# Transposing the merged branch output by VectorE block transposes and a DRAM round trip for the first three output chunks, in place of TensorE transposes

A Trainium2 kernel in raw Bass, reviewed for correctness before it was run.

## The reference

~~~python
import math
import jax, jax.numpy as jnp
from jax import lax
import numpy as np
D_MODEL = 2048
BATCH = 1
SEQ = 256
DEPTH = 1
EPS = 1e-6
CHUNK = 128
A_GROUPS = 8
A_WIDTH = 1024
A_GROUP_DIM = A_WIDTH // A_GROUPS
B_WIDTH = 1024
SHORT_CONV = 3
ATTN_HEADS = 8
ATTN_HEAD_DIM = 128
C_WIDTH = ATTN_HEADS * ATTN_HEAD_DIM
IDX_HEADS = 16
IDX_HEAD_DIM = 64
TOPK_MAX = 256
Q_BLOCK = 128
NUM_BUCKETS = 32
MAX_DISTANCE = 128
NEG_INF = -1e30
SECTION_SIZES = (
    A_WIDTH, A_WIDTH, A_WIDTH,
    B_WIDTH, B_WIDTH, B_WIDTH, B_WIDTH,
    C_WIDTH, C_WIDTH, C_WIDTH, C_WIDTH,
    IDX_HEADS * IDX_HEAD_DIM, IDX_HEAD_DIM, IDX_HEADS,
    D_MODEL, D_MODEL, D_MODEL,
)
IN_COLS = 18512
kernel_name = "hybrid_gated_sgu_shortconv_dsa"
def rmsnorm(x, g):
    xf = x.astype(jnp.float32)
    y = xf * lax.rsqrt(jnp.mean(xf * xf, axis=-1, keepdims=True) + EPS)
    return (y * g.astype(jnp.float32)).astype(x.dtype)
def t5_bucket(dist):
    n = jnp.maximum(dist, 0)
    max_exact = NUM_BUCKETS // 2
    nf = jnp.maximum(n, 1).astype(jnp.float32)
    large = max_exact + (jnp.log(nf / max_exact) / math.log(MAX_DISTANCE / max_exact)
                         * (NUM_BUCKETS - max_exact)).astype(jnp.int32)
    large = jnp.minimum(large, NUM_BUCKETS - 1)
    return jnp.where(n < max_exact, n, large)
def split_columns(p):
    outs = []
    off = 0
    for size in SECTION_SIZES:
        outs.append(p[..., off:off + size])
        off += size
    return outs
def spatial_gating(u, v, ws, bias):
    b_, L, _ = v.shape
    n_chunks = L // CHUNK
    mask = jnp.tril(jnp.ones((CHUNK, CHUNK), dtype=bool))
    ws = jnp.where(mask[None], ws, jnp.zeros_like(ws))
    v5 = v.reshape(b_, n_chunks, CHUNK, A_GROUPS, A_GROUP_DIM)
    mixed = jnp.einsum('gts,bnsgc->bntgc', ws, v5) + bias.T[None, None, :, :, None]
    return u * mixed.reshape(b_, L, A_WIDTH)
def short_gated_conv(gate_b, gate_c, x_in, conv_w):
    cx = gate_c * x_in
    conv = lax.conv_general_dilated(
        cx, conv_w[:, None, :].astype(cx.dtype), window_strides=(1,),
        padding=[(SHORT_CONV - 1, 0)], dimension_numbers=('NWC', 'WIO', 'NWC'),
        feature_group_count=B_WIDTH)
    return gate_b * conv
def dsa_attention(q, k, v, iq, ik, iw, rel_bias, topk):
    b_, L, _ = q.shape
    nb = L // Q_BLOCK
    qb_all = q.reshape(b_, nb, Q_BLOCK, ATTN_HEADS, ATTN_HEAD_DIM).swapaxes(0, 1)
    iq_all = iq.reshape(b_, nb, Q_BLOCK, IDX_HEADS, IDX_HEAD_DIM).swapaxes(0, 1)
    iw_all = (iw * (IDX_HEADS ** -0.5 * IDX_HEAD_DIM ** -0.5)).reshape(
        b_, nb, Q_BLOCK, IDX_HEADS).swapaxes(0, 1)
    k4 = k.reshape(b_, L, ATTN_HEADS, ATTN_HEAD_DIM)
    v4 = v.reshape(b_, L, ATTN_HEADS, ATTN_HEAD_DIM)
    key_pos = jnp.arange(L, dtype=jnp.int32)
    starts = jnp.arange(nb, dtype=jnp.int32) * Q_BLOCK
    scale = ATTN_HEAD_DIM ** -0.5
    gather = jax.vmap(lambda tb, ib: tb[ib])
    def block(args):
        qb, iqb, iwb, start = args
        qpos = start + jnp.arange(Q_BLOCK, dtype=jnp.int32)
        rel = jax.nn.relu(jnp.einsum('bqhd,bsd->bqsh', iqb, ik))
        score = jnp.einsum('bqsh,bqh->bqs', rel, iwb).astype(jnp.float32)
        causal = key_pos[None, None, :] <= qpos[None, :, None]
        score = jnp.where(causal, score, NEG_INF)
        _, idx = lax.top_k(score, topk)
        k_sel = gather(k4, idx)
        v_sel = gather(v4, idx)
        dist = qpos[None, :, None] - idx
        bias = rel_bias[t5_bucket(dist)].astype(jnp.float32)
        logits = jnp.einsum('bqhd,bqkhd->bqhk', qb, k_sel).astype(jnp.float32) * scale
        logits = logits + jnp.transpose(bias, (0, 1, 3, 2))
        logits = jnp.where((dist >= 0)[:, :, None, :], logits, NEG_INF)
        p = jax.nn.softmax(logits, axis=-1)
        return jnp.einsum('bqhk,bqkhd->bqhd', p.astype(v_sel.dtype), v_sel)
    out = lax.map(block, (qb_all, iq_all, iw_all, starts))
    return out.swapaxes(0, 1).reshape(b_, L, C_WIDTH)
def setup_inputs(seed: int = 0) -> dict:
    key = jax.random.key(seed)
    ks = jax.random.split(key, 14)
    f32 = jnp.float32
    nrm = lambda k, shape, s: jax.random.normal(k, shape, f32) * s
    return {
        "x": nrm(ks[0], (BATCH, SEQ, D_MODEL), 1.0),
        "norm_g": 1.0 + nrm(ks[1], (DEPTH, D_MODEL), 0.02),
        "w_in": nrm(ks[2], (DEPTH, D_MODEL, IN_COLS), D_MODEL ** -0.5),
        "a_ws": nrm(ks[3], (DEPTH, A_GROUPS, CHUNK, CHUNK), CHUNK ** -0.5),
        "a_b": 1.0 + nrm(ks[4], (DEPTH, A_GROUPS, CHUNK), 0.1),
        "b_conv": nrm(ks[5], (DEPTH, SHORT_CONV, B_WIDTH), SHORT_CONV ** -0.5),
        "p_a": nrm(ks[6], (DEPTH, A_WIDTH, D_MODEL), A_WIDTH ** -0.5),
        "p_b": nrm(ks[7], (DEPTH, B_WIDTH, D_MODEL), B_WIDTH ** -0.5),
        "p_c": nrm(ks[8], (DEPTH, C_WIDTH, D_MODEL), C_WIDTH ** -0.5),
        "w_o": nrm(ks[9], (DEPTH, D_MODEL, D_MODEL), D_MODEL ** -0.5),
        "rel_bias": nrm(ks[10], (NUM_BUCKETS, ATTN_HEADS), 0.5),
        "final_g": 1.0 + nrm(ks[11], (D_MODEL,), 0.02),
    }
def reference(x, norm_g, w_in, a_ws, a_b, b_conv, p_a, p_b, p_c, w_o, rel_bias, final_g):
    L = x.shape[1]
    topk = min(TOPK_MAX, L // 4)
    for l in range(DEPTH):
        h = rmsnorm(x, norm_g[l])
        proj = jnp.einsum('bsd,de->bse', h, w_in[l])
        (a_u, a_v, a_z, b_bg, b_cg, b_x, b_z, c_q, c_k, c_v, c_z,
         i_q, i_k, i_w, g_a, g_b, g_c) = split_columns(proj)
        y_a = spatial_gating(a_u, a_v, a_ws[l], a_b[l]) * jax.nn.silu(a_z)
        y_b = short_gated_conv(b_bg, b_cg, b_x, b_conv[l]) * jax.nn.silu(b_z)
        y_c = dsa_attention(c_q, c_k, c_v, i_q, i_k, i_w, rel_bias, topk) * jax.nn.silu(c_z)
        m = (jax.nn.sigmoid(g_a) * (y_a @ p_a[l])
             + jax.nn.sigmoid(g_b) * (y_b @ p_b[l])
             + jax.nn.sigmoid(g_c) * (y_c @ p_c[l]))
        x = x + m @ w_o[l]
    return rmsnorm(x, final_g)
_drawn_inputs = setup_inputs
def setup_inputs(seed=0):
    import zlib
    import numpy as np
    out = dict(_drawn_inputs(seed))
    spreads = {}
    factors = {'norm_g': 3.01, 'final_g': 8.444, 'a_b': 5.079, 'rel_bias': 4.338}
    for name, (base, spread) in spreads.items():
        noise = np.random.default_rng([zlib.crc32(name.encode()), seed]).standard_normal(out[name].shape)
        drawn = base * np.exp(spread * noise) if base else spread * noise
        out[name] = __import__('jax').numpy.asarray(drawn.astype(out[name].dtype))
    for name, factor in factors.items():
        out[name] = (out[name] * factor).astype(out[name].dtype)
    return out
~~~

## The kernel before

This version passed the check below.

Parts that the change does not touch are left out, as marked.

~~~python
from contextlib import ExitStack
import concourse.bass as bass
from concourse import mybir
F32 = mybir.dt.float32
F32R = mybir.dt.float32r
ACT = mybir.ActivationFunctionType
ALU = mybir.AluOpType
AX_X = mybir.AxisListType.X
P = 128
SEQ = 256
D = 2048
T = SEQ // P
KD = D // P
WIDTH = 1024
KW = WIDTH // P
HEADS = 8
IDX_HEADS = 16
IDX_DIM = 64
TOPK = 64
BUCKETS = 32
MAX_DISTANCE = 128
TAPS = 3
TURN = 32
QUARTERS = P // TURN
SKEW = 3 * P
EPS = 1e-6
NEG = -1e30
TAKEN = -3e38
SCALE = float(P) ** -0.5
WARM_UP = 14
PIECES = [(0, 256), (256, 512), (512, 1024), (1024, 1536), (1536, 2048)]
N = 512
RING = 4
KS = 2
SUB = KD // KS
SUBP = KW // KS
A_U, A_V, A_Z = 0, 1024, 2048
B_G, B_C, B_X, B_Z = 3072, 4096, 5120, 6144
C_Q, C_K, C_V, C_Z = 7168, 8192, 9216, 10240
I_Q, I_K = 11264, 12288
G_A, G_B, G_C = 12368, 14416, 16464
IKW = IDX_DIM + IDX_HEADS
# ... lines 43 to 53 left out
SUB5 = SUB4 + 4 * SUB
SUB6 = SUB5 + 8 * SUB
SUB7 = SUB6 + 8 * SUB
SUBP0 = SUB7 + 2 * SUB
SUBO = SUBP0 + 4 * 3 * SUBP
CH1, CH2, CH3, CH4, CH5, CH6, CH7, CHP, CHO = 0, 4, 12, 14, 18, 26, 34, 36, 48
Q, K, V, BG, BX, BZ = 0, 2, 4, 6, 8, 10
EARLY = 12
CZ, IQ, BC, AZ, YB, AU, AV, GB, GC, GA = 0, 2, 2, 2, 2, 4, 6, 6, 10, 14
KEEP = 18
def trunk(nc, x, norm_g, w_in, a_ws, a_b, b_conv, p_a, p_b, p_c, w_o, rel_bias, final_g,
          flip, buckets, out):
    table_dram = nc.dram_tensor("bias_table", (HEADS, SKEW), F32).ap()
    iq_away, prob_away, qk_away, cg_away = (nc.dram_tensor(f"{n}_away", (w, P, P), F32).ap()
                                            for n, w in (("iq", T), ("prob", 3), ("qk", 2 * T), ("cg", 2 * T)))
    yc_away, ya_away = (nc.dram_tensor(f"{n}_away", (T, KW, P, P), F32).ap() for n in ("yc", "ya"))
    rows = lambda w: w.rearrange("(k p) n -> p k n", p=P)
    w_in_v, w_o_v = rows(w_in[0]), rows(w_o[0])
    p_v = [rows(p_c[0]), rows(p_a[0]), rows(p_b[0])]
    x_v = x[0].rearrange("(t p) d -> p t d", p=P)
    out_v = out[0].rearrange("(t p) d -> p t d", p=P)
    with ExitStack() as ctx:
        def sb(name, shape, dt=F32):
            return ctx.enter_context(nc.sbuf_tensor(name, shape, dt))
        def sem(name):
            return ctx.enter_context(nc.semaphore(name))
        raw = sb("raw", [P, RING, KS * N])
        wh = sb("wh", [P, RING, KS * N], F32R)
        wl = sb("wl", [P, RING, KS * N], F32R)
        hh = sb("hh", [P, KD, SEQ], F32R)
        hl = sb("hl", [P, KD, SEQ], F32R)
        guard = nc.sbuf_tensor("early", [P, T, EARLY * N], F32)
        early = guard.__enter__()
# ... lines 87 to 89 left out
        keep = sb("keep", [P, T, KEEP * N])
        ws_t = sb("ws_t", [P, KW, P])
        ident = sb("ident", [P, P])
        flip_s = sb("flip_s", [P, P])
# ... lines 94 to 98 left out
        psum = ctx.enter_context(nc.psum_tensor("psum", [P, 8, N], F32))
        acc = [psum[:, t] for t in range(T)]
        bank = [psum[:, 2 + i] for i in range(6)]
        acc_p = [[psum[:, T * b + t] for t in range(T)] for b in range(3)]
        bank_m = [psum[:, 6 + i] for i in range(2)]
        def section(buf, slot, n=2):
            return buf[:, :, slot * N:(slot + n) * N]
        def chunk(buf, slot, t):
            return buf[:, t, bass.ds(slot * N, N)]
        def block(buf, slot, i):
            return buf[:, :, bass.ds(slot * N + i * P, P)]
        def blk(ap):
            return ap.rearrange("p (a c) -> p a c", c=P)
        def blocks(ap):
            return ap.rearrange("p t (j b) -> p t j b", b=TURN)
        def turned(ap):
            return ap.rearrange("p (t j b) -> p t j b", j=QUARTERS, b=TURN)
        def mirrored(ap):
            return turned(ap)[:, :, :, ::-1]
        def branch_pair(i):
            slot, first = ((CZ, 0), (AU, KW), (YB, 2 * KW))[i // 4]
            k = 2 * (i % 4)
            return first + k, keep[:, :, slot * N + k * P:slot * N + (k + 2) * P].rearrange("p t (k c) -> p k t c", c=P)
        x_s = section(keep, 4, 4)
        squared = section(keep, 0, 4)
        g_s = early[0:KD, 1, N:N + P]
        g_t = early[:, 1, 2 * N:2 * N + KD]
        one = early[:, 1, 3 * N:3 * N + 1]
        one_root = early[:, 1, 3 * N + 1:3 * N + 2]
        ikw_acc = psum[0:IKW, 2, 0:SEQ]
        row_acc = psum[0:IDX_DIM, 2, SEQ:]
        x_t = [psum[:, 2 + k // 2 % 6, k % 2 * SEQ:(k % 2 + 1) * SEQ] for k in range(KD)]
        diag = early[:, 1, 4 * N:4 * N + SEQ]
        ones = early[:, 1, 5 * N:5 * N + IDX_DIM]
        inv_row = early[0:IDX_DIM, 1, 6 * N:6 * N + SEQ]
# ... lines 134 to 145 left out
        iq_x = keep[:, 1, 5 * N:5 * N + SEQ]
        iq_t = blk(iq_x)
        mask = keep[:, 1, 6 * N:6 * N + 384]
        top8 = stats[:, 0:16].rearrange("p (b c) -> p b c", b=2)
        qk_b = keep[:, 1, 12 * N:13 * N]
        qk_x = keep[:, 1, 13 * N:14 * N]
        qk_t = blk(qk_x)
        logit = keep[:, 1, 14 * N:14 * N + 384]
        prob = keep[:, 1, 15 * N:15 * N + 384]
        prob_x = keep[:, 1, 16 * N:16 * N + 384]
        prob_t = blk(prob_x)
        prob_b = keep[:, 1, 17 * N:17 * N + 384]
        nmax, rowsum, rrow = stats[:, 16:18], stats[:, 18:20], stats[:, 20:22]
        cg_b = early[:, 1, 2 * N:3 * N]
        cg_x = early[:, 1, 3 * N:4 * N]
        cx, cb = cg_x[:, 0:SEQ], cg_x[:, SEQ:]
        conv_y = early[:, 0, 3 * N + SEQ:4 * N]
        wsg = early[:, 0, 2 * N:2 * N + P]
        merged = section(keep, 0, 1)
        part = section(keep, 1, 1)
        x_o = section(keep, 2, 4)
        fg_all = keep[:, 0, 10 * N:14 * N]
        y_out = section(keep, 14, 4)
        ssq = stats[:, 22:32].rearrange("p (t c) -> p t c", t=T)
        var, root, inv, tmp2 = stats[:, 32:34], stats[:, 34:36], stats[:, 36:38], stats[:, 38:40]
        rest, warm = stats[:, 40:42], stats[:, 42:43]
        x_loaded = [sem(f"x_loaded{i}") for i in range(len(PIECES))]
        g_loaded = sem("g_loaded")
        ident_ready, small_loaded = sem("ident_ready"), sem("small_loaded")
        raw_loaded = [sem(f"raw_loaded{s}") for s in range(RING)]
        high_split = sem("high_split")
        low_split = sem("low_split")
        sub_used = sem("sub_used")
        tile0_done = sem("tile0_done")
        evac = [sem(f"evac{t}") for t in range(T)]
# ... lines 181 to 192 left out
        silu_ready, gate_step = sem("silu_ready"), sem("gate_step")
        qk_turned, qk_landed, logit_done = sem("qk_turned"), sem("qk_landed"), sem("logit_done")
        soft_step, prob_ready, prob_turned, prob_landed = sem("soft_step"), sem("prob_ready"), sem("prob_turned"), sem("prob_landed")
        pv_done, yc_step = sem("pv_done"), sem("yc_step")
        rrow_ready, norm_prob = sem("rrow_ready"), sem("norm_prob")
        cg_turned, cg_landed = sem("cg_turned"), sem("cg_landed")
        conv_step = sem("conv_step")
        iq_spilled, qk_spilled, prob_spilled = sem("iq_spilled"), sem("qk_spilled"), sem("prob_spilled")
        cg_spilled, yc_spilled, ya_spilled = sem("cg_spilled"), sem("yc_spilled"), sem("ya_spilled")
        yc_turned, yc_landed = sem("yc_turned"), sem("yc_landed")
        ya_turned, ya_landed = sem("ya_turned"), sem("ya_landed")
        wsg_ready, mix_done, ya_ready = sem("wsg_ready"), sem("mix_done"), sem("ya_ready")
        yh_ready, yl_ready = sem("yh_ready"), sem("yl_ready")
        sig_ready, merge_step, merge_ready = sem("sig_ready"), sem("merge_step"), sem("merge_ready")
        mt_done, mh_ready, ml_ready = sem("mt_done"), sem("mh_ready"), sem("ml_ready")
        xo_loaded, fg_loaded, ssq_ready = sem("xo_loaded"), sem("fg_loaded"), sem("ssq_ready")
        xo_ready = [sem(f"xo_ready{t}") for t in range(T)]
        xf_ready, inv_ready, stored = sem("xf_ready"), sem("inv_ready"), sem("stored")
        y_ready = [sem(f"y_ready{n}") for n in ("_vector", "_scalar")]
        half_done, y_stored = sem("half_done"), sem("y_stored")
        rest_ready, last_ready = sem("rest_ready"), sem("last_ready")
        block_ = ctx.enter_context(nc.Block())
        @block_.sync
        def _(sp):
            def load_x(i):
                c = slice(*PIECES[i])
                sp.dma_start(x_s[:, :, c], x_v[:, :, c]).then_inc(x_loaded[i], 16)
            def load_first(g):
                sp.dma_start(raw[:, g].rearrange("p (k c) -> p k c", k=KS),
                             w_in_v[:, KS * g:KS * g + KS, C_Z:C_Z + N]).then_inc(raw_loaded[g], 16)
            def load(n, slot, k0, weights, col):
                sp.wait_ge(low_split, n - RING + 1)
                sp.dma_start(raw[:, slot].rearrange("p (k c) -> p k c", k=KS),
                             weights[:, k0:k0 + KS, bass.ds(col, N)]).then_inc(raw_loaded[slot], 16)
            load_first(0)
            load_x(0)
# ... lines 229 to 241 left out
            for g in range(SUB):
                load(SUB1 + SUB + g, (SUB1 + g) % RING, KS * g, w_in_v, C_Z + N)
            first = SUB1 + 2 * SUB
            for col, count in PHASE1[1:] + PHASE2 + PHASE3 + PHASE4 + PHASE5 + PHASE6 + PHASE7:
                with sp.Fori(0, count) as c:
                    for g in range(SUB):
                        load(first + SUB * c + g, (SUB1 + g) % RING, KS * g, w_in_v, col + N * c)
                first += SUB * count
            with sp.Fori(0, 4) as j:
                for b in range(3):
                    for g in range(SUBP):
# ... lines 253 to 256 left out
            with sp.Fori(0, 4) as j:
                for g in range(SUB):
                    load(SUBO + SUB * j + g, (SUB1 + g) % RING, KS * g, w_o_v, N * j)
            sp.wait_ge(merge_ready, 4 * T)
            sp.dma_start(fg_all, final_g.unsqueeze(0).to_broadcast([P, D])).then_inc(fg_loaded, 16)
            for i in range(2):
# ... lines 263 to 271 left out
        def _(pool):
# ... lines 273 to 286 left out
            for i in range(QUARTERS):
                pool.dma_start(bias[i * TURN:(i + 1) * TURN],
                               bass.AP(table_dram.tensor, P - TURN - i * TURN, [[1, TURN], [SKEW, HEADS], [1, SEQ]])).then_inc(bias_loaded, 16)
            pool.wait_ge(small_ready, 4)
            pool.affine_select(out=ws_t[:], in_=ws_t[:], compare_op=ALU.is_ge, fill=0.0, base=0,
                               pattern=[[0, KW], [1, P]], channel_multiplier=-1).then_inc(ws_masked, 1)
            def spill(src, away, spilled):
                count = src.shape[1] // P
                for i in range(QUARTERS):
                    pool.dma_start(bass.AP(away.tensor, i * TURN, [[P, TURN], [TURN * P, count * QUARTERS], [1, TURN]]),
                                   src[i * TURN:(i + 1) * TURN].rearrange("a (j b) -> a j b", b=TURN)).then_inc(spilled, 16)
            def fetch(dst, away, landed):
                count = dst.shape[1] // P
                pool.dma_start(blk(dst), bass.AP(away.tensor, 0, [[P, P], [P * P, count], [1, P]])).then_inc(landed, 16)
            def spill_branch(src, away, spilled, t):
                count = src.shape[2] // P
# ... lines 303 to 305 left out
            def fetch_branch(dst, away, landed):
                count = dst.shape[2] // P
                for t in range(T):
                    pool.dma_start(blk(dst[:, t]), bass.AP(away.tensor, t * KW * P * P, [[P, P], [P * P, count], [1, P]])).then_inc(landed, 16)
            for c in range(KW):
                pool.wait_ge(iq_turned, c + 1)
# ... lines 312 to 317 left out
            pool.wait_ge(ws_masked, 1)
            def causal(ap, done, count):
                for i in range(QUARTERS):
                    here = ap[i * TURN:(i + 1) * TURN]
# ... lines 322 to 340 left out
            def spill_probs(v):
                pool.wait_ge(prob_turned, v + 1)
                spill(prob_b, prob_away, prob_spilled)
            for v in range(HEADS):
                pool.wait_ge(qk_turned, 2 * v + 2)
                spill(qk_b, qk_away, qk_spilled)
                if v >= 2:
                    fetch_probs(v - 2)
# ... lines 349 to 361 left out
            for c in range(KW):
                pool.wait_ge(cg_turned, 2 * c + 2)
                spill(cg_b, cg_away, cg_spilled)
                if c < 2:
                    fetch_probs(HEADS - 2 + c)
                pool.wait_ge(cg_spilled, 64 * c + 64)
                if c >= 1:
                    pool.wait_ge(conv_step, 4 * c)
                fetch(cg_x, cg_away, cg_landed)
                if c == 0:
                    spill_probs(HEADS - 1)
                if c in (3, 4):
                    pool.wait_ge(yc_turned, HEADS)
                    spill_branch(section(early, BZ), yc_away, yc_spilled, c - 3)
                if c == 5:
                    exchange_ya(0)
                if c == 6:
                    pool.wait_ge(yc_spilled, 128)
                    fetch_branch(section(keep, CZ), yc_away, yc_landed)
            exchange_ya(1)
            pool.wait_ge(fg_loaded, 16)
            for j in range(4):
                for t in range(T if j < 3 else 1):
                    c = slice(j * N, (j + 1) * N)
                    pool.wait_ge(xo_ready[t], j + 1)
                    pool.tensor_tensor(y_out[:, t, c], x_o[:, t, c], fg_all[:, c], ALU.mult).then_inc(xf_ready, 1)
        @block_.scalar
        def _(act):
            def split(n, slot, turn, width=KS * N):
                act.wait_ge(raw_loaded[slot], 16 * (turn + 1))
                act.copy(wh[:, slot, 0:width], raw[:, slot, 0:width]).then_inc(high_split, 1)
            def split_ahead(base, it, per, g):
                act.wait_ge(sub_used, base + per * it + g + 1)
                split(0, (SUB1 + g) % RING, (base - SUB1) // RING + (per // RING) * it + (SUB1 + g) // RING + 1)
            def move(q, dst):
                act.wait_ge(tile0_done, q + 1)
# ... lines 398 to 401 left out
            def square(t, i):
                half = slice(i * WIDTH, (i + 1) * WIDTH)
                act.activation(squared[:, t, half], x_s[:, t, half], ACT.Square, scale=D ** -0.5,
                               accum_out=ssq[:, t, i:i + 1]).then_inc(sq_done, 1)
            act.wait_ge(gt_done, 1)
            act.copy(g_t, bank[5][:, 0:KD]).then_inc(gt_ready, 1)
            split(0, 0, 0)
            act.wait_ge(gt_ready, 1)
            for j in range(SUB):
                act.wait_ge(xt_done, j + 1)
                for k in range(KS * j, KS * j + KS):
                    act.activation(hh[:, k], x_t[k], ACT.Copy, scale=g_t[:, k:k + 1]).then_inc(hh_ready, 1)
                if j in (3, 4):
                    act.wait_ge(x_loaded[j - 1], 16)
# ... lines 416 to 439 left out
            act.wait_ge(small_done, 3)
            act.copy(ab_t[:], bank[1][:, 0:KW]).then_inc(small_ready, 1)
            act.copy(conv_t[:], bank[1][:, KW:KW + TAPS * KW].rearrange("p (r k) -> p r k", r=TAPS)).then_inc(small_ready, 1)
            for i in range(2):
                act.copy(ws_t[:, 4 * i:4 * i + 4], blk(bank[2 + i])).then_inc(small_ready, 1)
            act.wait_ge(table_done, 1)
            act.copy(table, bank[4][0:HEADS, 0:SKEW]).then_inc(table_ready, 1)
            act.wait_ge(iwt_done, 1)
            for t in range(T):
# ... lines 449 to 455 left out
            act.wait_ge(iwf_done, 1)
            act.copy(iw[:], bank[5][:, 0:T * IDX_HEADS].rearrange("p (t h) -> p t h", t=T)).then_inc(iw_ready, 1)
            act.wait_ge(table_stored, 16)
            def relus(i):
# ... lines 460 to 491 left out
            def exponents(v):
                act.wait_ge(soft_step, 4 * v + 4)
                if first_visit(v) >= 1:
                    act.wait_ge(prob_turned, v)
                for i, part_ in enumerate((slice(0, P), slice(P, 384))):
                    act.activation(prob[:, part_], logit[:, part_], ACT.Exp, bias=nmax[:, i:i + 1],
                                   accum_out=rowsum[:, i:i + 1]).then_inc(prob_ready, 1)
            def attention_chunk(c):
                for g in range(SUB):
                    if g == 4 and first_visit(c) >= 1:
                        exponents(c - 1)
                    if g == SUB - 1:
                        move(CH5 + c, chunk(keep, AZ + c, 0))
                    split_ahead(SUB5, c, SUB, g)
            for c in range(3):
                attention_chunk(c)
            with act.Fori(3, 8) as c:
                attention_chunk(c)
            act.wait_ge(evac[1], CH6)
            act.wait_ge(evac[0], CH6)
            act.activation(section(keep, AZ), section(keep, AZ), ACT.Silu).then_inc(silu_ready, 1)
            def mixing_chunk(c):
                for g in range(SUB):
                    if g == 0:
                        act.copy(wsg, ws_t[:, bass.ds(c, 1)].rearrange("p a t -> p (a t)")).then_inc(wsg_ready, 1)
                    if g == 4 and first_visit(c) == 0:
                        exponents(7)
                    if g == SUB - 1:
                        move(CH6 + c, chunk(keep, GC + c, 0))
                    split_ahead(SUB6, c, SUB, g)
            for c in range(3):
                mixing_chunk(c)
            with act.Fori(3, 8) as c:
                mixing_chunk(c)
            for c in range(2):
                for g in range(SUB):
                    n = SUB * c + g
                    if 2 <= n < 14:
                        k, y = branch_pair(n - 2)
                        if n == 2:
                            act.wait_ge(yc_landed, 16 * T)
                        if n == 6:
                            act.wait_ge(ya_landed, 32 * T)
                        if n == 10:
                            act.wait_ge(conv_step, 4 * KW)
                        act.copy(yh[:, k:k + 2].rearrange("p k (t c) -> p k t c", t=T), y).then_inc(yh_ready, 1)
                    if g == SUB - 1:
                        move(CH7 + c, chunk(keep, GB + c, 0))
                    split_ahead(SUB7, c, SUB, g)
            act.wait_ge(evac[0], CHP)
            act.wait_ge(evac[1], CHP)
            def high_merged(j, i):
                act.wait_ge(mt_done, 2 * j + i + 1)
                act.copy(hh[:, bass.ds(4 * j + 2 * i, 2)], bank_m[i].rearrange("p (k t) -> p k t", k=2)).then_inc(mh_ready, 1)
            def outputs(j, first):
                for n in range(3 * SUBP):
                    if n % SUBP == 0:
                        gate = (GC, GA, GB)[n // SUBP]
                        here = keep[:, :, bass.ds((gate + j) * N, N)]
                        act.activation(here, here, ACT.Sigmoid).then_inc(sig_ready, 1)
                    if n in (2, 3) and not first:
                        high_merged(j - 1, n - 2)
                    split_ahead(SUBP0, j, 3 * SUBP, n)
            outputs(0, True)
            with act.Fori(1, 4) as j:
                outputs(j, False)
            def squares(j, t):
                act.wait_ge(xo_ready[t], j + 1)
                act.activation(part[:, t], x_o[:, t, bass.ds(j * N, N)], ACT.Square, scale=D ** -0.5,
                               accum_out=ssq[:, t, bass.ds(j, 1)]).then_inc(ssq_ready, 1)
            for g in range(SUB):
                if g in (2, 3):
                    high_merged(3, g - 2)
                split_ahead(SUBO, 0, SUB, g)
            with act.Fori(1, 3) as j:
                for g in range(SUB):
                    if g == 1:
                        for t in range(T):
                            squares(j - 1, t)
                    split_ahead(SUBO, j, SUB, g)
# ... lines 572 to 585 left out
            for i in (2, 3):
                here = y_out[:, 0, i * N:(i + 1) * N]
                act.activation(here, here, ACT.Copy, scale=inv[:, 0:1]).then_inc(y_ready[1], 1)
            act.wait_ge(rest_ready, 2)
            act.wait_ge(last_ready, 1)
            root_of_row(1, 4)
            act.wait_ge(inv_ready, 3)
            for i in (1, 2):
                here = y_out[:, 1, i * N:(i + 1) * N]
                act.activation(here, here, ACT.Copy, scale=inv[:, 1:2]).then_inc(y_ready[1], 1)
            act.wait_ge(y_ready[1], 4)
            act.dma_start(out_v[:, 1, N:3 * N], y_out[:, 1, N:3 * N]).then_inc(y_stored, 16)
        @block_.vector
        def _(dve):
            def split(n, slot, width=KS * N):
                dve.wait_ge(high_split, n + 1)
                dve.tensor_tensor(wl[:, slot, 0:width], raw[:, slot, 0:width], wh[:, slot, 0:width].bitcast(F32),
                                  ALU.subtract).then_inc(low_split, 1)
            def split_ahead(base, it, per, g):
                split(base + per * it + g + RING, (SUB1 + g) % RING)
# ... lines 606 to 614 left out
            for j in range(SUB):
                dve.wait_ge(hh_ready, KS * j + KS)
                for k in range(KS * j, KS * j + KS):
                    dve.scalar_tensor_tensor(hl[:, k], x_t[k], g_t[:, k:k + 1], hh[:, k].bitcast(F32),
                                             ALU.mult, ALU.subtract).then_inc(hl_ready, 1)
                if j == SUB - 1:
                    dve.wait_ge(sq_done, 2 * T)
# ... lines 622 to 724 left out
            def normalised(v, i):
# ... lines 726 to 731 left out
                if i >= 1:
                    dve.wait_ge(prob_landed, 16 * v)
                dve.transpose(mirrored(prob_b), blocks(blk(prob))).then_inc(prob_turned, 1)
            def gated(v, i):
                dve.wait_ge(pv_done, v + 1)
# ... lines 737 to 739 left out
                dve.wait_ge(yc_step, v + 1)
                dve.transpose(block(early, BZ, v), here).then_inc(yc_turned, 1)
            def attention_step(g, v, i):
                if g == 0 and i < 8:
# ... lines 744 to 764 left out
            def mixing_chunk(c):
                for g in range(SUB):
# ... lines 767 to 769 left out
                    if g == 3:
                        dve.wait_ge(mix_done, c + 1)
                        dve.scalar_tensor_tensor(block(keep, AU, c), bank[4][:, 0:SEQ].rearrange("p (t s) -> p t s", t=T),
                                                 ab_t[:, bass.ds(c, 1)], block(keep, AU, c), ALU.add,
                                                 ALU.mult).then_inc(ya_ready, 1)
                        for b in {3: (0, 1), 4: (2, 3)}.get(c, (c - 1,) if c >= 5 else ()):
# ... lines 776 to 778 left out
                    if g == 6:
                        dve.wait_ge(cg_landed, 16 * c + 16)
                        tap = [conv_t[:, r, bass.ds(c, 1)] for r in range(TAPS)]
                        dve.tensor_scalar(conv_y, cx, tap[2], None, ALU.mult).then_inc(conv_step, 1)
                        for r in range(1, TAPS):
# ... lines 784 to 787 left out
                        dve.tensor_tensor(block(keep, YB, c), conv_y.rearrange("p (t s) -> p t s", t=T),
                                          blk(cb), ALU.mult).then_inc(conv_step, 1)
                    if g == SUB - 1:
                        move(0, SUB6 + SUB * c + g, chunk(keep, GC + c, 1))
# ... lines 792 to 795 left out
            for c in range(2):
                for g in range(SUB):
                    n = SUB * c + g
                    if n == 0:
                        turn_ya(KW - 1)
                    if 2 <= n < 14:
                        k, y = branch_pair(n - 2)
                        dve.wait_ge(yh_ready, n - 1)
                        dve.tensor_tensor(yl[:, k:k + 2].rearrange("p k (t c) -> p k t c", t=T), y,
                                          yh[:, k:k + 2].bitcast(F32).rearrange("p k (t c) -> p k t c", t=T),
                                          ALU.subtract).then_inc(yl_ready, 1)
                    if g == SUB - 1:
                        move(0, SUB7 + n, chunk(keep, GB + c, 1))
                    split_ahead(SUB7, c, SUB, g)
            def low_merged(j, i):
                dve.wait_ge(mh_ready, 2 * j + i + 1)
                here = bass.ds(4 * j + 2 * i, 2)
                dve.tensor_tensor(hl[:, here], bank_m[i].rearrange("p (k t) -> p k t", k=2), hh[:, here].bitcast(F32),
                                  ALU.subtract).then_inc(ml_ready, 1)
            def outputs(j, first):
                for n in range(3 * SUBP):
                    if n in (2, 3) and not first:
                        low_merged(j - 1, n - 2)
                    if n % SUBP == SUBP - 1:
                        b = n // SUBP
                        gate = (GC, GA, GB)[b]
                        dst = merged if b == 0 else part
                        dve.wait_ge(sig_ready, 3 * j + b + 1)
                        dve.wait_ge(tile0_done, CHP + 3 * j + b + 1)
                        dve.tensor_tensor(dst[:, 0], acc_p[b][0], keep[:, 0, bass.ds((gate + j) * N, N)], ALU.mult).then_inc(evac[0], 1)
                        dve.wait_ge(sub_used, SUBP0 + 3 * SUBP * j + n + 1)
                        dve.tensor_tensor(dst[:, 1], acc_p[b][1], keep[:, 1, bass.ds((gate + j) * N, N)], ALU.mult).then_inc(evac[1], 1)
                        for t in range(T if b else 0):
                            dve.wait_ge(evac[t], CHP + 3 * j + b + 1)
                            if b == 2:
                                dve.wait_ge(merge_step, T * j + t + 1)
                            dve.tensor_tensor(merged[:, t], merged[:, t], part[:, t],
                                              ALU.add).then_inc(merge_step if b == 1 else merge_ready, 1)
                    split_ahead(SUBP0, j, 3 * SUBP, n)
            outputs(0, True)
            with dve.Fori(1, 4) as j:
                outputs(j, False)
            def residual(j, t):
                here = x_o[:, t, bass.ds(j * N, N)]
                dve.tensor_tensor(here, psum[:, bass.ds(T * j + t, 1)].rearrange("p a n -> p (a n)"), here,
                                  ALU.add).then_inc(xo_ready[t], 1)
            dve.wait_ge(xo_loaded, 16)
            for g in range(SUB):
                if g in (2, 3):
                    low_merged(3, g - 2)
                split_ahead(SUBO, 0, SUB, g)
            with dve.Fori(1, 3) as j:
                for g in range(SUB):
                    if g == 0:
                        dve.wait_ge(sub_used, SUBO + SUB * j)
                        for t in range(T):
# ... lines 852 to 881 left out
            def scale(t, i):
                here = y_out[:, t, i * N:(i + 1) * N]
                dve.tensor_scalar(here, here, inv[:, t:t + 1], None, ALU.mult).then_inc(y_ready[0], 1)
            dve.wait_ge(sub_used, SUBO + SUB * 3 + RING)
            dve.tensor_tensor(x_o[:, 1, 3 * N:], psum[:, T * 3 + 1], x_o[:, 1, 3 * N:], ALU.add).then_inc(norm_step, 1)
# ... lines 887 to 917 left out
        def _(pe):
# ... lines 919 to 1007 left out
            pe.wait_ge(ik_ready, 3)
            def index(i, first=False):
                pe.wait_ge(iq_landed, 16 * i + 16)
                if not first:
# ... lines 1012 to 1017 left out
                mm.then_inc(index_done, 1)
            def index_chunk(c, before, after, first=False):
                for g in range(SUB):
                    product(SUB2 + SUB * c + g, (SUB1 + g) % RING, g, g == SUB - 1, hh, hl, KS * g, CH2 + c, free=evac)
# ... lines 1022 to 1057 left out
            def attention_chunk(c):
                for g in range(SUB):
                    product(SUB5 + SUB * c + g, (SUB1 + g) % RING, g, g == SUB - 1, hh, hl, KS * g, CH5 + c, free=evac)
                    if g == 1:
                        attention(c, first_visit(c))
            for c in range(3):
                attention_chunk(c)
            with pe.Fori(3, 8) as c:
                attention_chunk(c)
            def mixing_chunk(c):
                i = first_visit(c)
                for g in range(SUB):
                    product(SUB6 + SUB * c + g, (SUB1 + g) % RING, g, g == SUB - 1, hh, hl, KS * g, CH6 + c, free=evac)
                    if g == 1:
                        if i < 3:
# ... lines 1073 to 1077 left out
            for c in range(3):
                mixing_chunk(c)
            with pe.Fori(3, 8) as c:
                mixing_chunk(c)
            for c in range(2):
                for g in range(SUB):
                    n = SUB * c + g
                    product(SUB7 + n, (SUB1 + g) % RING, g, g == SUB - 1, hh, hl, KS * g, CH7 + c, free=evac)
            def transpose_merged(j):
                pe.wait_ge(merge_ready, T * j + T)
                for i in range(2):
                    for k in range(2):
                        for t in range(T):
                            mm = transpose(bank_m[i][:, (2 * k + t) * P:(2 * k + t + 1) * P],
                                           merged[:, t, (2 * i + k) * P:(2 * i + k + 1) * P])
                    mm.then_inc(mt_done, 1)
            def outputs(j, first):
                for n in range(3 * SUBP):
                    b, g = n // SUBP, n % SUBP
                    free = evac if b == 0 or not first else None
                    product(SUBP0 + 3 * SUBP * j + n, (SUB1 + n) % RING, g, g == SUBP - 1, yh, yl,
                            b * KW + KS * g, CHP + 3 * j + b - (0 if first else 2), free=free, dst=acc_p[b])
                    if n == 1 and not first:
                        transpose_merged(j - 1)
            pe.wait_ge(yl_ready, 12)
            outputs(0, True)
            with pe.Fori(1, 4) as j:
                outputs(j, False)
            def acc_o(j):
                return [psum[:, bass.ds(T * j + t, 1)].rearrange("p a n -> p (a n)") for t in range(T)]
            pe.wait_ge(ml_ready, 6)
            for g in range(SUB):
                if g == SUB - 2:
                    pe.wait_ge(ml_ready, 8)
                product(SUBO + g, (SUB1 + g) % RING, g, g == SUB - 1, hh, hl, KS * g, CHO - 2, free=evac, dst=acc_o(0))
                if g == 1:
                    transpose_merged(3)
            with pe.Fori(1, 3) as j:
                for g in range(SUB):
                    product(SUBO + SUB * j + g, (SUB1 + g) % RING, g, g == SUB - 1, hh, hl, KS * g, 0, dst=acc_o(j))
            for g in range(RING):
                product(SUBO + SUB * 3 + g, (SUB1 + g) % RING, g, False, hh, hl, KS * g, 0, dst=acc_o(3), close=g == RING - 1)
            for g in range(RING, SUB):
                product(SUBO + SUB * 3 + g, (SUB1 + g) % RING, g, g == SUB - 1, hh, hl, KS * g, 0, dst=acc_o(3), tiles=(0,))
            for i in range(2):
                cols, dst = slice(i * SEQ, (i + 1) * SEQ), psum[:, i, 0:SEQ]
                for k in range(RING * KS, KD):
                    slot, j = (SUB1 + k // KS) % RING, k % KS
                    w_h, w_l = (w[:, slot].rearrange("p (k c) -> p k c", k=KS)[:, j, cols] for w in (wh, wl))
                    pe.matmul(dst, hh[:, k, P:], w_h, start=k == RING * KS, stop=False)
                    pe.matmul(dst, hh[:, k, P:], w_l, start=False, stop=False)
                    mm = pe.matmul(dst, hl[:, k, P:], w_h, start=False, stop=k == KD - 1)
                    if i == 1 and k % KS == KS - 1:
                        mm.then_inc(sub_used, 1)
                if i == 0:
                    mm.then_inc(half_done, 1)
def first_visit(c):
    return c if isinstance(c, int) else 3
_INS = ['x', 'norm_g', 'w_in', 'a_ws', 'a_b', 'b_conv', 'p_a', 'p_b', 'p_c', 'w_o', 'rel_bias', 'final_g']
def _constants():
    import numpy as np
    eye = np.eye(P, dtype=np.float32)
    dist = np.maximum(SEQ - 1 - np.arange(SKEW), 0)
# ... lines 1141 to 1144 left out
    flip = eye.reshape(QUARTERS, TURN, P)[:, ::-1].reshape(P, P)
    return {"flip": np.ascontiguousarray(flip), "buckets": onehot}
def kernel(**inputs):
    import numpy as np
    import concourse.bacc as bacc
    from concourse.bass_utils import run_bass_kernel_spmd
# ... lines 1151 to 1153 left out
    args = [nc.dram_tensor(name, a.shape, F32, kind="ExternalInput").ap() for name, a in arrays.items()]
    out = nc.dram_tensor("out", (1, SEQ, D), F32, kind="ExternalOutput").ap()
# ... lines 1156 to 1159 left out
~~~

## The change

The merged activations of chunks 0 to 2 no longer pass through TensorE and PSUM to become the stationary operand of the last projection. VectorE transposes 32×32 blocks into the retired `ws_t` buffer. The Pool queue then spills them to `merged_away` and fetches them back, fully transposed, into the spent `GA` gate slots. ScalarE and VectorE split that into `hh` and `hl` later in the following chunk, so TensorE can stay on matmuls. Chunk 3 keeps the TensorE path, because nothing is left to hide a round trip behind.

~~~diff
--- before.py
+++ after.py
@@ -65,8 +65,9 @@
           flip, buckets, out):
     table_dram = nc.dram_tensor("bias_table", (HEADS, SKEW), F32).ap()
     iq_away, prob_away, qk_away, cg_away = (nc.dram_tensor(f"{n}_away", (w, P, P), F32).ap()
                                             for n, w in (("iq", T), ("prob", 3), ("qk", 2 * T), ("cg", 2 * T)))
+    merged_away = nc.dram_tensor("merged_away", (2 * KW, P, P), F32).ap()
     yc_away, ya_away = (nc.dram_tensor(f"{n}_away", (T, KW, P, P), F32).ap() for n in ("yc", "ya"))
     rows = lambda w: w.rearrange("(k p) n -> p k n", p=P)
     w_in_v, w_o_v = rows(w_in[0]), rows(w_o[0])
     p_v = [rows(p_c[0]), rows(p_a[0]), rows(p_b[0])]
@@ -114,8 +115,11 @@
         def turned(ap):
             return ap.rearrange("p (t j b) -> p t j b", j=QUARTERS, b=TURN)
         def mirrored(ap):
             return turned(ap)[:, :, :, ::-1]
+        def merged_pair(j, i):
+            first = (GA + j) * N + 2 * i * P
+            return keep[:, :, first:first + 2 * P].rearrange("p t (k c) -> p k t c", c=P)
         def branch_pair(i):
             slot, first = ((CZ, 0), (AU, KW), (YB, 2 * KW))[i // 4]
             k = 2 * (i % 4)
             return first + k, keep[:, :, slot * N + k * P:slot * N + (k + 2) * P].rearrange("p t (k c) -> p k t c", c=P)
@@ -161,8 +165,9 @@
         cx, cb = cg_x[:, 0:SEQ], cg_x[:, SEQ:]
         conv_y = early[:, 0, 3 * N + SEQ:4 * N]
         wsg = early[:, 0, 2 * N:2 * N + P]
         merged = section(keep, 0, 1)
+        merged_b = ws_t[:].rearrange("p k c -> p (k c)")
         part = section(keep, 1, 1)
         x_o = section(keep, 2, 4)
         fg_all = keep[:, 0, 10 * N:14 * N]
         y_out = section(keep, 14, 4)
@@ -204,8 +209,9 @@
         wsg_ready, mix_done, ya_ready = sem("wsg_ready"), sem("mix_done"), sem("ya_ready")
         yh_ready, yl_ready = sem("yh_ready"), sem("yl_ready")
         sig_ready, merge_step, merge_ready = sem("sig_ready"), sem("merge_step"), sem("merge_ready")
         mt_done, mh_ready, ml_ready = sem("mt_done"), sem("mh_ready"), sem("ml_ready")
+        merged_turned, merged_spilled, merged_landed = sem("merged_turned"), sem("merged_spilled"), sem("merged_landed")
         xo_loaded, fg_loaded, ssq_ready = sem("xo_loaded"), sem("fg_loaded"), sem("ssq_ready")
         xo_ready = [sem(f"xo_ready{t}") for t in range(T)]
         xf_ready, inv_ready, stored = sem("xf_ready"), sem("inv_ready"), sem("stored")
         y_ready = [sem(f"y_ready{n}") for n in ("_vector", "_scalar")]
@@ -378,8 +384,15 @@
                 if c == 6:
                     pool.wait_ge(yc_spilled, 128)
                     fetch_branch(section(keep, CZ), yc_away, yc_landed)
             exchange_ya(1)
+            for j in range(3):
+                pool.wait_ge(merged_turned, j + 1)
+                spill(merged_b, merged_away, merged_spilled)
+                pool.wait_ge(merged_spilled, 64 * j + 64)
+                for t in range(T):
+                    pool.dma_start(blk(keep[:, t, (GA + j) * N:(GA + j + 1) * N]),
+                                   bass.AP(merged_away.tensor, t * 4 * P * P, [[P, P], [P * P, 4], [1, P]])).then_inc(merged_landed, 16)
             pool.wait_ge(fg_loaded, 16)
             for j in range(4):
                 for t in range(T if j < 3 else 1):
                     c = slice(j * N, (j + 1) * N)
@@ -540,21 +553,26 @@
                     split_ahead(SUB7, c, SUB, g)
             act.wait_ge(evac[0], CHP)
             act.wait_ge(evac[1], CHP)
             def high_merged(j, i):
-                act.wait_ge(mt_done, 2 * j + i + 1)
-                act.copy(hh[:, bass.ds(4 * j + 2 * i, 2)], bank_m[i].rearrange("p (k t) -> p k t", k=2)).then_inc(mh_ready, 1)
+                act.wait_ge(mt_done, i + 1)
+                act.copy(hh[:, 4 * j + 2 * i:4 * j + 2 * i + 2], bank_m[i].rearrange("p (k t) -> p k t", k=2)).then_inc(mh_ready, 1)
+            def high_landed(j, i):
+                if i == 0:
+                    act.wait_ge(merged_landed, 16 * T * j + 16 * T)
+                act.copy(hh[:, 4 * j + 2 * i:4 * j + 2 * i + 2].rearrange("p k (t c) -> p k t c", t=T),
+                         merged_pair(j, i)).then_inc(mh_ready, 1)
             def outputs(j, first):
                 for n in range(3 * SUBP):
                     if n % SUBP == 0:
                         gate = (GC, GA, GB)[n // SUBP]
                         here = keep[:, :, bass.ds((gate + j) * N, N)]
                         act.activation(here, here, ACT.Sigmoid).then_inc(sig_ready, 1)
-                    if n in (2, 3) and not first:
-                        high_merged(j - 1, n - 2)
+                    if n in (8, 9) and not first:
+                        high_landed(j - 1, n - 8)
                     split_ahead(SUBP0, j, 3 * SUBP, n)
             outputs(0, True)
-            with act.Fori(1, 4) as j:
+            for j in range(1, 4):
                 outputs(j, False)
             def squares(j, t):
                 act.wait_ge(xo_ready[t], j + 1)
                 act.activation(part[:, t], x_o[:, t, bass.ds(j * N, N)], ACT.Square, scale=D ** -0.5,
@@ -808,15 +826,28 @@
                         move(0, SUB7 + n, chunk(keep, GB + c, 1))
                     split_ahead(SUB7, c, SUB, g)
             def low_merged(j, i):
                 dve.wait_ge(mh_ready, 2 * j + i + 1)
-                here = bass.ds(4 * j + 2 * i, 2)
+                here = slice(4 * j + 2 * i, 4 * j + 2 * i + 2)
                 dve.tensor_tensor(hl[:, here], bank_m[i].rearrange("p (k t) -> p k t", k=2), hh[:, here].bitcast(F32),
                                   ALU.subtract).then_inc(ml_ready, 1)
+            def low_landed(j, i):
+                dve.wait_ge(mh_ready, 2 * j + i + 1)
+                here = slice(4 * j + 2 * i, 4 * j + 2 * i + 2)
+                dve.tensor_tensor(hl[:, here].rearrange("p k (t c) -> p k t c", t=T), merged_pair(j, i),
+                                  hh[:, here].bitcast(F32).rearrange("p k (t c) -> p k t c", t=T),
+                                  ALU.subtract).then_inc(ml_ready, 1)
+            def turn_merged(j):
+                dve.wait_ge(merge_ready, T * j + T)
+                if j >= 1:
+                    dve.wait_ge(merged_spilled, 64 * j)
+                dve.transpose(merged_b.rearrange("p (t c) -> p t c", t=T), merged).then_inc(merged_turned, 1)
             def outputs(j, first):
                 for n in range(3 * SUBP):
-                    if n in (2, 3) and not first:
-                        low_merged(j - 1, n - 2)
+                    if n == 1 and not first:
+                        turn_merged(j - 1)
+                    if n in (8, 9) and not first:
+                        low_landed(j - 1, n - 8)
                     if n % SUBP == SUBP - 1:
                         b = n // SUBP
                         gate = (GC, GA, GB)[b]
                         dst = merged if b == 0 else part
@@ -832,9 +863,9 @@
                             dve.tensor_tensor(merged[:, t], merged[:, t], part[:, t],
                                               ALU.add).then_inc(merge_step if b == 1 else merge_ready, 1)
                     split_ahead(SUBP0, j, 3 * SUBP, n)
             outputs(0, True)
-            with dve.Fori(1, 4) as j:
+            for j in range(1, 4):
                 outputs(j, False)
             def residual(j, t):
                 here = x_o[:, t, bass.ds(j * N, N)]
                 dve.tensor_tensor(here, psum[:, bass.ds(T * j + t, 1)].rearrange("p a n -> p (a n)"), here,
@@ -1096,10 +1127,8 @@
                     b, g = n // SUBP, n % SUBP
                     free = evac if b == 0 or not first else None
                     product(SUBP0 + 3 * SUBP * j + n, (SUB1 + n) % RING, g, g == SUBP - 1, yh, yl,
                             b * KW + KS * g, CHP + 3 * j + b - (0 if first else 2), free=free, dst=acc_p[b])
-                    if n == 1 and not first:
-                        transpose_merged(j - 1)
             pe.wait_ge(yl_ready, 12)
             outputs(0, True)
             with pe.Fori(1, 4) as j:
                 outputs(j, False)
~~~

## The check

The check is the build for the chip, then a run in the instruction-level simulator with its race detector on. The run must end, and the outputs must be finite and agree with the reference within bounds. The ways it can end:

A. it passes
B. a data race: two accesses to the same memory (SBUF, PSUM or DRAM) that nothing orders, a PSUM bank conflict among them
C. a semaphore race: a wait that different increments can meet, or an increment or clear that is not ordered with a wait and can change what the wait sees
D. deadlock or hang: instructions wait on each other for ever, whether the build finds the cycle, the simulator stops, or the run times out
E. NaN or inf turns up in an output or on the way
F. wrong values: finite, but they differ from the reference by more than the check allows
G. a read of memory that was never written or still holds another tile's data, or an access out of bounds
H. the build refuses the kernel: no space, an operand or instruction that the hardware rules do not allow, or a check of the builder such as low-precision accumulation
I. the chip stops the program with an error

## The review, before the run

**Layout.** `turn_merged` puts `merged[32i+b, R]` at `merged_b[32i+a, 32jj+b]`, with R = 32jj+a counted over `(t c)`. `spill` has count 8 and writes that element to `away[R*128 + 32i+b]`, so `away[R, p] = merged[p, R]`. The fetch at offset `t * 4 * P * P` gives `keep[p, t, a*128+c] = merged[c, t, a*128+p]`. `merged_pair` views this as `p k t c`, and `hh` is viewed the same way. This is the order that `bank_m` gave with `(2 * k + t) * P`. Only 8 of the 16 blocks of `merged_away` are used, and every block fetched was written.

**`ws_t` as `merged_b`.** The last readers are the ScalarE copies into `wsg`. They reach VectorE through `wsg_ready`, the mixing matmul and `dve.wait_ge(mix_done, c + 1)`, all before the output phase. Reuse between chunks waits for `merged_spilled >= 64 * j`. Four DMAs of 16 make 64 per chunk, and the next spill cannot start before that wait, so no later increment can satisfy it early.

**`merged_away`.** The fetch waits for `64 * j + 64`. Spill j+1 must follow fetch j. The order runs from `merged_landed` to the ScalarE copy, `mh_ready`, `low_landed(j)`, the next `turn_merged`, `merged_turned` and then Pool. It holds.

**`GA + j` slots.** The gate is read in the b=1 multiply of chunk j. The b=1 add waits for both `evac` counts, the b=2 add waits for `merge_step`, and `turn_merged` waits for `merge_ready`, so the fetch comes after the gate read. `y_out` later overwrites slots 14 to 17. That write follows `xo_ready`, which follows TensorE's `ml_ready` waits and therefore both split reads.

**Counts.**
- `merged_landed` rises by 32 per chunk, against waits of 32, 64 and 96.
- `mh_ready` gets 6 increments from the landed path and 2 from `high_merged(3, …)`. VectorE waits for 1 through 8.
- `ml_ready` reaches 6 in `outputs(3)` and 8 at the tail, as TensorE expects.
- `mt_done` now counts only `transpose_merged(3)`, and `i + 1` matches that.

**Deadlock.** ScalarE blocks at n=8 for `merged_landed`. Pool needs only the VectorE transpose at n=1, which needs adds already issued in the previous chunk. Splits issued up to n=7 cover weight blocks through n=11, so TensorE can finish the chunk meanwhile. Pool reaches `fg_loaded` only after the third fetch, and nothing in that fetch depends on `fg_all`. No cycle exists.

**`hh` and `hl`.** The output products use `yh` and `yl`. Phase 7 reads of `hh` are over by `evac >= CHP`. TensorE reads `hh` again only after `ml_ready >= 6`.

**PSUM.** Banks 6 and 7 are now written once by the tail transposes. The wait for `ml_ready >= 8` still precedes `acc_o(3)`.

**Build.** The unrolled ScalarE and VectorE loops use plain integers, which `outputs(0, True)` already did. The 4-D operands match those of `branch_pair`. `spill` and 3-D `dve.transpose` are reused forms, and no SBUF is added. Three extra semaphores should fit.

**Numerics.** The block transpose moves fp32 values unchanged, and the high/low split is the same arithmetic.

**Least trusted place.** VectorE reads `merged` in `turn_merged(j - 1)` at n=1 and overwrites `merged[:, 0]` at n=3, with no wait on `merged_turned`. The `tile0_done` wait there does not help, because that product's low half was split at n=11 of the previous chunk, before the transpose. Only VectorE program order separates the two.

This is a write after a read on one in-order engine. The earlier instruction streams its inputs before the later one writes, with two splits in between. The Trainium skill's VectorE page reports the same-engine hazard for read-after-write, and the kernel guards that kind with `merge_ready`, `evac` and `merge_step`. Writing `part` for b=2 ahead of the `merge_step` wait shows the same habit, although there the split at n=7 also orders it indirectly. A detector that demanded a semaphore even here would report a race, but that is unlikely.

Chances: A 78%, B 10%, C 2%, D 3%, E 1%, F 2%, G 1%, H 2%, I 1%.

Forecast: A

## The result

The version failed with a data race.

~~~text
RaceCondition: Single-core race (core 0)
WRITE(keep) without proper synchronization with prior op READ(keep) which is DVE instruction #632, but this WRITE is only synchronized with DVE instructions through #630.
Prior Instruction I-3889 : DVE StreamTranspose wait:S[merge_ready]>=2 out=[dt.float32@ws_t_set:[[1024, 128], [1, 1024]]] in=[dt.float32@keep_set:[[18432, 128], [9216, 2], [1, 512]]]  update:S[merged_turned]++1
Current Instruction I-3896 : DVE TensorTensor wait:S[tile0_done]>=40 out=[dt.float32@keep_set:[[18432, 128], [1, 512]]] in=[dt.float32@psum_set:[[4096, 128], [1, 512]], dt.float32@keep_set+5632:[[18432, 128], [1, 512]]] op=AluOpType.mult  update:S[evac0]++1
~~~

## The repair

A later version passed the same check. Against the failing version:

~~~diff
--- before.py
+++ after.py
@@ -845,18 +845,20 @@
                 for n in range(3 * SUBP):
                     if n == 1 and not first:
                         turn_merged(j - 1)
                     if n in (8, 9) and not first:
                         low_landed(j - 1, n - 8)
                     if n % SUBP == SUBP - 1:
                         b = n // SUBP
                         gate = (GC, GA, GB)[b]
                         dst = merged if b == 0 else part
+                        if b == 0 and not first:
+                            dve.wait_ge(merged_turned, j)
                         dve.wait_ge(sig_ready, 3 * j + b + 1)
                         dve.wait_ge(tile0_done, CHP + 3 * j + b + 1)
                         dve.tensor_tensor(dst[:, 0], acc_p[b][0], keep[:, 0, bass.ds((gate + j) * N, N)], ALU.mult).then_inc(evac[0], 1)
                         dve.wait_ge(sub_used, SUBP0 + 3 * SUBP * j + n + 1)
                         dve.tensor_tensor(dst[:, 1], acc_p[b][1], keep[:, 1, bass.ds((gate + j) * N, N)], ALU.mult).then_inc(evac[1], 1)
                         for t in range(T if b else 0):
                             dve.wait_ge(evac[t], CHP + 3 * j + b + 1)
                             if b == 2:
                                 dve.wait_ge(merge_step, T * j + t + 1)
~~~

## Why

The two instructions can be placed from the message. The prior one is the `StreamTranspose` with `wait:S[merge_ready]>=2`. `turn_merged(j)` waits for `T * j + T`, which is 2 at j=0, so this is `turn_merged(0)`, issued at n=1 of `outputs(1, False)`. It reads both tiles of `merged`, which is slot 0 of `keep`.

The current one is the multiply with `tile0_done>=40`. `CHP + 3 * j + b + 1` with CHP=36 gives 40 at j=1, b=0. Its second input, `keep_set+5632`, is slot 11, which is GC + 1. It writes `merged[:, 0]` at n=3 of the same chunk. This is a write after a read, both on VectorE.

VectorE's stream around there, in code order, is:
- split n=11 of chunk 0
- split n=0 of chunk 1
- `turn_merged(0)`
- splits n=1 and n=2
- the multiply at n=3

With each single wait folded into its instruction, as the printout shows them, the transpose is #632, the split at n=0 is #631 and the split at n=11 is #630.

The figure 630 follows from the waits. `tile0_done` reaching 40 means that TensorE has finished tile 0 of product SUBP0+15. `split(base + per * it + g + RING, ...)` produces the low half of that weight block at SUBP0 + 11 + 4, the split at n=11 of chunk 0. So the wait proves completion through #630 and no further.

The other waits reach less far. The sigmoid behind `sig_ready` and the high splits that VectorE awaits at n=1 and n=2 rest on products whose low halves were split earlier still. The first VectorE wait that depends on `merged_turned` is `mh_ready` in `low_landed`, at n=8, after the write.

The version before had this ordering as a side effect. `low_merged(j - 1, n - 2)` ran at n=2 and n=3, ahead of the multiply, and waited for `mh_ready`. ScalarE raised that only after `mt_done`, so after TensorE had read `merged`. The change moved the reader to VectorE and the `mh_ready` wait to n=8 and n=9, and put nothing in their place.

The repair adds `if b == 0 and not first:` with `dve.wait_ge(merged_turned, j)` ahead of both multiplies into `merged`. `turn_merged` raises `merged_turned` by 1 on its own completion. When chunk j reaches n=3, `turn_merged(j - 1)` has been issued and its completion makes the count j: 1, 2 and 3 in the three chunks. The transpose stands earlier in VectorE's stream and needs nothing from the multiply, so the wait cannot block for ever. `not first` leaves out chunk 0, which has no earlier transpose.

The wait is on the reader's completion, so it is a real ordering and not only something that quiets the detector. Both added lines serve the fault, and the later version passed.

The tool reported only the pair at j=1, tile 0. By the same reading, `merged[:, 1]` and chunks 2 and 3 had the same gap. No run shows them reported separately. The numbering of instructions is inferred, though it fits 630 and 632 exactly.

## On a chip

Harm on a chip is unlikely but not shown either way: VectorE is one in-order queue, and the two split subtractions stand between the transpose's reads and the overwrite. The Trainium skill's page "VectorE: DVE Perf Modes" measures stale data for a read after a write on this engine, and says that one intervening op removed it; it reports no measurement of a write after a read between two instructions. If the write did overtake the read, the next chunk's product would enter the transposed operand as silent wrong values.

## The review in hindsight

The review found the exact pair, the missing wait on `merged_turned`, and even why `tile0_done` does not help: "that product's low half was split at n=11 of the previous chunk, before the transpose." It then chose A over B.

The step that went wrong is "A detector that demanded a semaphore even here would report a race, but that is unlikely." The in-order argument before it concerns what the engine does. It was applied without evidence to what the detector credits.

The supposed precedent did not support it. The review conceded that the `part` write at b=2 is ordered through the split at n=7, so it shows no bare write after read on VectorE that passes.

The removed lines would have shown the danger. `low_merged(j - 1, n - 2)` at n=2 and 3 had placed an `mh_ready` wait, fed by `mt_done`, in front of this very write. Asking what ordered the write before the change would have exposed a wait lost.

## What to carry to other kernels

When a read moves from one engine to another, or a wait moves later in the stream, list every write that the old wait also ordered, and name what orders each one now. In raw code with hand-placed semaphores, treat a write after a read on one engine as needing a wait or an explicit drain: this detector did not accept program order, even with two other instructions in between. To see what a wait proves, follow it back to the last instruction of the engine that the signaller depended on; if the reader comes after that, this wait does not guard the buffer.
